# A change to a kernel

A Trainium2 kernel in raw Bass. Each change is traced through the code before it is run; then its result is given, and at the end why.

## The inputs

From the reference program:

~~~python
D_MODEL = 1024
BATCH = 1
SEQ = 1024
DEPTH = 1
N_META = 16
BLOCK = 128
WINDOW = 128
NORM_EPS = 1e-6
SWA_HEADS = 8
SWA_KV_HEADS = 2
SWA_HEAD_DIM = 64
SWA_GROUP = SWA_HEADS // SWA_KV_HEADS
SWA_WIDTH = SWA_HEADS * SWA_HEAD_DIM
SWA_KV_WIDTH = SWA_KV_HEADS * SWA_HEAD_DIM
MLA_HEADS = 8
MLA_Q_LORA = 256
MLA_KV_LORA = 128
MLA_NOPE_DIM = 64
MLA_ROPE_DIM = 32
MLA_V_DIM = 64
MLA_QK_DIM = MLA_NOPE_DIM + MLA_ROPE_DIM
MLA_WIDTH = MLA_HEADS * MLA_V_DIM
ROPE_THETA = 10000.0
MIX_WIDTH = SWA_WIDTH + MLA_WIDTH
IN_SIZES = (SWA_WIDTH, SWA_KV_WIDTH, SWA_KV_WIDTH, MLA_Q_LORA, MLA_KV_LORA, MLA_ROPE_DIM)
IN_WIDTH = SWA_WIDTH + 2 * SWA_KV_WIDTH + MLA_Q_LORA + MLA_KV_LORA + MLA_ROPE_DIM
N_EXPERTS = 32
TOP_K = 4
D_FF = 1024
SWIGLU_LIMIT = 7.0
SWIGLU_ALPHA = 1.702
MOE_BLOCK = 128
kernel_name = "hymba_swa_mla_moe_encoder_block"
_drawn_inputs = setup_inputs
def setup_inputs(seed: int = 0) -> dict:
    key = jax.random.key(seed)
    ks = jax.random.split(key, 24)
    f32 = jnp.float32
    def nrm(k, shape, scale):
        return jax.random.normal(k, shape, f32) * scale
    def gain(k, shape):
        return 1.0 + 0.05 * jax.random.normal(k, shape, f32)
    L = DEPTH
    return {
        "x": nrm(ks[0], (BATCH, SEQ, D_MODEL), 1.0),
        "meta_tokens": nrm(ks[1], (N_META, D_MODEL), 1.0),
        "attn_norm_g": gain(ks[2], (L, D_MODEL)),
        "w_in": nrm(ks[3], (L, D_MODEL, IN_WIDTH), D_MODEL ** -0.5),
        "swa_q_norm_g": gain(ks[4], (L, SWA_HEAD_DIM)),
        "swa_k_norm_g": gain(ks[5], (L, SWA_HEAD_DIM)),
        "swa_sink": nrm(ks[6], (L, SWA_HEADS), 0.5),
        "mla_q_lat_norm_g": gain(ks[7], (L, MLA_Q_LORA)),
        "w_mla_q_up": nrm(ks[8], (L, MLA_Q_LORA, MLA_HEADS * MLA_QK_DIM), MLA_Q_LORA ** -0.5),
        "mla_kv_lat_norm_g": gain(ks[9], (L, MLA_KV_LORA)),
        "w_mla_kv_up": nrm(ks[10], (L, MLA_KV_LORA, MLA_HEADS * (MLA_NOPE_DIM + MLA_V_DIM)), MLA_KV_LORA ** -0.5),
        "mla_q_norm_g": gain(ks[11], (L, MLA_QK_DIM)),
        "mla_k_norm_g": gain(ks[12], (L, MLA_QK_DIM)),
        "w_out": nrm(ks[13], (L, MIX_WIDTH, D_MODEL), MIX_WIDTH ** -0.5),
        "ffn_norm_g": gain(ks[14], (L, D_MODEL)),
        "router_w": nrm(ks[15], (L, D_MODEL, N_EXPERTS), D_MODEL ** -0.5),
        "router_b": nrm(ks[16], (L, N_EXPERTS), 0.01),
        "w_gate": nrm(ks[17], (L, N_EXPERTS, D_MODEL, D_FF), D_MODEL ** -0.5),
        "b_gate": nrm(ks[18], (L, N_EXPERTS, D_FF), 0.01),
        "w_up": nrm(ks[19], (L, N_EXPERTS, D_MODEL, D_FF), D_MODEL ** -0.5),
        "b_up": nrm(ks[20], (L, N_EXPERTS, D_FF), 0.01),
        "w_down": nrm(ks[21], (L, N_EXPERTS, D_FF, D_MODEL), D_FF ** -0.5),
        "b_down": nrm(ks[22], (L, N_EXPERTS, D_MODEL), 0.01),
    }
def setup_inputs(seed=0):
    import zlib
    import numpy as np
    out = dict(_drawn_inputs(seed))
    spreads = {}
    factors = {'swa_sink': 3.428,
     'mla_q_lat_norm_g': 3.522,
     'mla_q_norm_g': 3.163,
     'mla_k_norm_g': 3.238,
     'b_gate': 8.0,
     'b_up': 8.0,
     'b_down': 8.0,
     'swa_k_norm_g': 2.69}
    for name, (base, spread) in spreads.items():
        noise = np.random.default_rng([zlib.crc32(name.encode()), seed]).standard_normal(out[name].shape)
        drawn = base * np.exp(spread * noise) if base else spread * noise
        out[name] = __import__('jax').numpy.asarray(drawn.astype(out[name].dtype))
    for name, factor in factors.items():
        out[name] = (out[name] * factor).astype(out[name].dtype)
    return out
~~~

## The kernel

This version passes the check below. Parts that the changes do not touch are left out, as marked.

~~~python
from contextlib import ExitStack
import concourse.bass as bass
from concourse import mybir
F32 = mybir.dt.float32
I32 = mybir.dt.int32
U32 = mybir.dt.uint32
ALU = mybir.AluOpType
ACT = mybir.ActivationFunctionType
AX = mybir.AxisListType
P = 128
D = 1024
SEQ = 1024
# ... lines 13 to 16 left out
DC = D // P
# ... lines 18 to 27 left out
E, TOPK, FF = 32, 4, 1024
FC = FF // P
SLOTS = 176
WIDTHS = (124, 128, 132, 136, 144, 152, 160, SLOTS)
HALF = SLOTS // 2
GROUP = 8
ROUNDS = -(-SEQ // SLOTS)
MOST = (SEQ * TOPK - E) // SLOTS + E
BLOCKS = -(-MOST // GROUP) * GROUP
LEAST = -(-SEQ * TOPK // SLOTS)
# ... lines 38 to 62 left out
def project(nc, io, keep):
    with ExitStack() as ctx:
        m = Mem(nc, ctx)
        w_in = m.sb("w_in_sb", [P, DC, C_END])
        w_qup = m.sb("w_qup", [P, Q_LORA // P, MLA_HEADS * QK])
        w_kvup = m.sb("w_kvup", [P, MLA_HEADS * (NOPE + VD)])
        g_attn = m.sb("g_attn", [P, DC])
# ... lines 70 to 81 left out
        normT = m.sb("normT", [P, 2, DC, P])
# ... lines 83 to 108 left out
        ident = keep["ident"]
# ... lines 110 to 112 left out
        w_in_in = [m.sem(f"w_in_in{k}") for k in range(DC)]
        gains_set = m.sem("gains_set")
        gains_one = m.sem("gains_one")
        x_in = [m.sem(f"x_in{i}") for i in range(3)]
# ... lines 117 to 162 left out
        with nc.Block() as block:
            @block.sync
            def _(sp):
                def load_x(t):
# ... lines 167 to 169 left out
                    sp.dma_start(xt[0:rows(t), t % 3, :], src).then_inc(x_in[t % 3], 16)
                load_x(0)
                for k in range(DC):
# ... lines 173 to 183 left out
            def _(act):
                link = chain(act, act_own)
                with nc.allow_non_contiguous_dma(reason="gains to one per partition, a few KiB in all"):
                    act.dma_start(ident[:], io["ident"]).then_inc(ident_in, 16)
                    act.dma_start(g_attn[:], io["attn_norm_g"][0].rearrange("(k p) -> p k", p=P))\
                        .then_inc(g_attn_in, 16)
                def x_stats(t):
                    n = rows(t)
                    act.wait_ge(x_in[t % 3], 16 * (t // 3 + 1))
# ... lines 193 to 204 left out
                def job(t, name):
                    j, n = place[t, name], rows(t)
                    bank = job_bank[:, j % 3, :]
                    act.wait_ge(job_done, j + 1)
                    h = 4 * int(name[-1]) if name[-1] in "01" else 0
                    if name == "qpairs":
                        last = nc.scalar.activation(
                            swa_qT[:, :, cols(t)], bank.rearrange("p (j q) -> p j q", q=P),
                            ACT.Copy, scale=swa_g[:, 0:1])
                    elif name == "lats":
                        nc.scalar.copy(swa_kT[:, cols(t)], bank[:, 0:n])
                        a = 0 if t < MT else 2
                        last = nc.scalar.copy(latT[:, a:3, 0:n],
                                              bank.rearrange("p (j q) -> p j q", q=P)[:, 1 + a:4, 0:n])
                    elif name in ("kv0", "kv1"):
                        kv = bank.rearrange("p (h c) -> p h c", c=NOPE + VD)
                        nc.scalar.copy(k_raw[0:n, h:h + 4, 0:NOPE], kv[0:n, :, 0:NOPE])
                        last = nc.scalar.copy(mla_v[0:n, t, h:h + 4, :], kv[0:n, :, NOPE:NOPE + VD])
                    elif name in ("q0", "q1"):
                        last = nc.scalar.copy(q_raw[:, h:h + 4, :],
                                              bank[:, 0:4 * QK].rearrange("p (h c) -> p h c", c=QK))
                    elif name in ("kT0", "kT1"):
                        last = nc.scalar.copy(mla_kT[:, h:h + 4, cols(t)],
                                              bank.rearrange("p (h q) -> p h q", q=P)[0:QK, :, 0:n])
                    else:
                        last = nc.scalar.activation(
                            mla_qT[:, h:h + 4, cols(t)], bank.rearrange("p (h q) -> p h q", q=P)[0:QK, :, :],
# ... lines 232 to 281 left out
            def _(dve):
# ... lines 283 to 299 left out
                for k in range(DC):
# ... lines 301 to 389 left out
            def _(pe):
# ... lines 391 to 395 left out
                def transposes(t, name, parts):
                    bank = start_job(t, name)
                    n = rows(t)
                    for i, part in parts:
                        w = part.shape[-1]
                        last = nc.tensor.transpose(bank[0:w, i * P:i * P + n], part, ident[0:n, 0:n])
                    last.then_inc(job_done, 1)
                def proj_part(t, part):
# ... lines 404 to 407 left out
                    for k in range(DC):
                        last = nc.tensor.matmul(proj_bank[0:n, part, 0:c1 - c0], normT[:, t % 2, k, 0:n],
                                                w_in[:, k, c0:c1], start=(k == 0), stop=(k == DC - 1))
                    last.then_inc(proj_done, 1)
                def transpose_x(t):
                    n = rows(t)
                    pe.wait_ge(x_normed, t + 1)
                    for b, freed in ((0, normT_lo), (1, normT_hi)):
                        if t >= 1:
                            pe.wait_ge(freed, t)
                        for k in range(4):
                            c = (4 * b + k) * P
                            last = nc.tensor.transpose(xT_bank[:, b, k * P:k * P + n],
                                                       xt[0:n, t % 3, c:c + P], ident[0:n, 0:n])
                        last.then_inc(xT_done, 1)
                pe.wait_ge(ident_in, 16)
                transpose_x(0)
                for s in range(-1, MT + 1):
                    n = rows(max(s, 0))
                    if s + 1 <= MT:
                        pe.wait_ge(normT_lo, s + 2)
                        pe.wait_ge(normT_hi, s + 2)
                        if s == -1:
                            pe.wait_ge(w_scaled, DC)
# ... lines 432 to 440 left out
                    if s >= 0:
# ... lines 442 to 444 left out
                        for hf in range(2):
                            bank = start_job(s, f"kv{hf}")
                            nc.tensor.matmul(bank[0:n, :], latT[:, 2, 0:n], w_kvup[:, hf * 512:(hf + 1) * 512],
                                             start=True, stop=True).then_inc(job_done, 1)
                        for hf in range(2) if s < MT else ():
                            bank = start_job(s, f"q{hf}")
                            for k in range(2):
                                last = nc.tensor.matmul(bank[:, 0:4 * QK], latT[:, k, :],
# ... lines 453 to 469 left out
def attend(nc, io, keep):
    UNITS = MLA_HEADS + SWA_HEADS
    with ExitStack() as ctx:
        m = Mem(nc, ctx)
        w_out = m.sb("w_out_sb", [P, DC, D])
# ... lines 475 to 480 left out
        probsT = m.sb("probsT", [P, 2, DC, P])
# ... lines 482 to 497 left out
        mixedT = m.sb("mixedT", [P, DC, P])
# ... lines 499 to 505 left out
        ident = keep["ident"]
# ... lines 507 to 576 left out
        with nc.Block() as block:
# ... lines 578 to 598 left out
            def _(pool):
# ... lines 600 to 602 left out
                for b in range(LEAST + 1, BLOCKS + 1):
                    pool.dma_start(io["y"][b * SLOTS:(b + 1) * SLOTS, :].rearrange("(p j) d -> p (j d)", p=HALF),
# ... lines 605 to 735 left out
            def _(pe):
# ... lines 737 to 743 left out
                def scores(n):
                    t, i = divmod(n, UNITS)
                    j = at_fill["unit", n]
                    bank = score_bank[:, j % 2, :]
                    wait_fill_free(pe, j)
                    if i < MLA_HEADS:
                        for half in range(2):
                            last = nc.tensor.matmul(bank[:, half * 512:(half + 1) * 512], mla_qT[:, i, cols(t)],
                                                    mla_kT[:, i, half * 512:(half + 1) * 512], start=True, stop=True)
                    else:
                        g, pair = divmod(i - MLA_HEADS, PAIRS)
                        r = slice(g * HD, (g + 1) * HD)
                        for at, key, keys, _, _ in band_parts(t):
                            last = nc.tensor.matmul(bank[:, at:at + keys], swa_qT[r, pair, cols(t)],
                                                    swa_kT[r, key:key + keys], start=True, stop=True)
                    last.then_inc(scores_done, 1)
                def transpose_probs(n):
                    t, i = divmod(n, UNITS)
                    pe.wait_ge(exp_done, n + 1)
                    if i < MLA_HEADS:
                        if at_act["unit", n]:
                            pe.wait_ge(act_T_out, at_act["unit", n])
                        for k in range(4):
                            last = nc.tensor.transpose(act_bank[:, k * P:(k + 1) * P],
                                                       probs[:, n % 2, k * P:(k + 1) * P], ident[:])
# ... lines 769 to 771 left out
                    if i < MLA_HEADS:
                        for k in range(4):
                            last = nc.tensor.transpose(dve_bank[:, k * P:(k + 1) * P],
                                                       probs[:, n % 2, (4 + k) * P:(5 + k) * P], ident[:])
                    else:
                        for at, _, keys, _, slot in band_parts(t):
                            last = nc.tensor.transpose(dve_bank[0:keys, slot * P:(slot + 1) * P],
                                                       probs[:, n % 2, at:at + keys], ident[:])
                    last.then_inc(dve_T_done, 1)
                def values(n):
                    t, i = divmod(n, UNITS)
                    pe.wait_ge(dve_T_out, at_dve["unit", n] + 1)
                    if i < MLA_HEADS:
# ... lines 785 to 787 left out
                        for k in range(DC):
# ... lines 789 to 803 left out
                for n in range(TILES * UNITS + 8):
# ... lines 805 to 811 left out
                    if i == 9 and t < TILES:
                        pe.wait_ge(act_T_out, at_act["meta", t])
                        nc.tensor.transpose(act_bank[:, 0:P], meta_p[:], ident[:]).then_inc(act_T_done, 1)
# ... lines 815 to 822 left out
                    if i == 3 and t >= 1:
                        pe.wait_ge(swa_mixed, t)
                        pe.wait_ge(mla_mixed, t)
                        for bank, out, done, key, c0 in ((act_bank, act_T_out, act_T_done, at_act["mixed", t - 1], 0),
                                                         (dve_bank, dve_T_out, dve_T_done, at_dve["mixed", t - 1], 4)):
                            pe.wait_ge(out, key)
                            for k in range(4):
                                c = (c0 + k) * P
                                last = nc.tensor.transpose(bank[:, k * P:(k + 1) * P], mixed[:, c:c + P], ident[:])
                            last.then_inc(done, 1)
                    if i == 5 and t >= 1:
# ... lines 834 to 839 left out
                        for half in range(2):
                            for k in range(DC):
                                last = nc.tensor.matmul(score_bank[:, j % 2, half * 512:(half + 1) * 512],
                                                        mixedT[:, k, :], w_out[:, k, half * 512:(half + 1) * 512],
                                                        start=(k == 0), stop=(k == DC - 1))
                        last.then_inc(scores_done, 1)
def route(nc, io, keep):
    with ExitStack() as ctx:
        m = Mem(nc, ctx)
        w_router = m.sb("w_router", [P, DC, E])
# ... lines 850 to 861 left out
        normT = m.sb("normT_r", [P, 2, DC, P])
# ... lines 863 to 869 left out
        before = m.sb("before", [P, TILES + 1, E])
# ... lines 871 to 885 left out
        ident, gates, slot_i = keep["ident"], keep["gates"], keep["slot_i"]
# ... lines 887 to 912 left out
        with nc.Block() as block:
# ... lines 914 to 923 left out
            def _(pool):
# ... lines 925 to 930 left out
                for t in range(TILES):
                    for k in range(TOPK):
                        pool.indirect_dma_start(
# ... lines 934 to 936 left out
                            bounds_check=(BLOCKS + 1) * SLOTS - 1, oob_is_err=False).then_inc(scattered, 16)
# ... lines 938 to 965 left out
            def _(dve):
# ... lines 967 to 1021 left out
                for r in range(1, ROUNDS):
                    link(v.scalar_tensor_tensor(blocks[:], count_bank[:, 0:E], float(r * SLOTS), blocks[:],
# ... lines 1024 to 1026 left out
                link(v.tensor_scalar(first_slot[:], first_slot[:], float(SLOTS), float(SLOTS), ALU.mult, ALU.add))
# ... lines 1028 to 1043 left out
                link(v.scalar_tensor_tensor(filled[:], block_no[:], -float(SLOTS), filled[:], ALU.mult, ALU.add))
                link(v.tensor_scalar(filled[:], filled[:], -float(SLOTS), None, ALU.add))
                link(v.tensor_scalar(width_no[:], filled[:], float(WIDTHS[0]), None, ALU.is_gt))
                for width in WIDTHS[1:-1]:
                    link(v.scalar_tensor_tensor(width_no[:], filled[:], float(width), width_no[:],
                                                ALU.is_gt, ALU.add))
                link(v.tensor_scalar(owner[:], owner[:], float(E), float(len(WIDTHS)), ALU.is_ge, ALU.mult))
# ... lines 1051 to 1053 left out
            def _(pe):
                for t in range(TILES + 1):
                    if t < TILES:
                        pe.wait_ge(h_normed, t + 1)
                        for b, freed in ((0, normT_lo), (1, normT_hi)):
                            if t >= 1:
                                pe.wait_ge(freed, t)
                            for k in range(4):
                                c = (4 * b + k) * P
                                last = nc.tensor.transpose(xT_bank[:, b, k * P:(k + 1) * P],
                                                           normed[:, t % 2, c:c + P], ident[:])
                            last.then_inc(xT_done, 1)
                    if t >= 1:
# ... lines 1067 to 1072 left out
                        for k in range(DC):
                            last = nc.tensor.matmul(logit_bank[:, (t - 1) % 2, 0:E], normT[:, (t - 1) % 2, k, :],
                                                    w_router[:, k, :], start=(k == 0), stop=(k == DC - 1))
# ... lines 1076 to 1083 left out
def experts(nc, io, keep):
    with ExitStack() as ctx:
        m = Mem(nc, ctx)
        HF = FF // 2
        w_gate = m.sb("w_gate_sb", [P, 2, DC, HF])
        w_up = m.sb("w_up_sb", [P, 2, DC, HF])
        w_down = m.sb("w_down_sb", [P, 2, FC, D // 2])
        bias_rows = m.sb("bias_rows", [3 * FC, P])
        bias_gu = m.sb("bias_gu", [P, 2 * FC])
        bias_next = m.sb("bias_next", [P, FC])
        bias_down = m.sb("bias_down", [P, FC])
        slot_rows = m.sb("slot_rows", [HALF, 2], U32)
        x_rows = m.sb("x_rows", [HALF, 2, D])
        xT = m.sb("xT", [P, DC, SLOTS])
        g_in = m.sb("g_in", [P, 2, SLOTS])
        u_in = m.sb("u_in", [P, 2, SLOTS])
        sig = m.sb("sig", [P, 2, SLOTS])
        g_sig = m.sb("g_sig", [P, 2, SLOTS])
        hidden = m.sb("hidden", [P, FC, SLOTS])
        yT = m.sb("yT", [P, DC, SLOTS])
        y_rows = m.sb("y_rows", [HALF, 2, D])
        spare = m.sb("spare", [P, 8])
        g_bank = m.ps("g_bank", [P, 2, 512])
        u_bank = m.ps("u_bank", [P, 2, 512])
        act_bank = m.ps("act_bank_e", [P, 512])
        dve_bank = m.ps("dve_bank_e", [P, 512])
        down_bank = m.ps("down_bank", [P, 2, 512])
        ident = keep["ident"]
        gate_in = [m.sem(f"gate_in{i}") for i in range(2)]
        up_in = [m.sem(f"up_in{i}") for i in range(2)]
        down_in = [m.sem(f"down_in{i}") for i in range(2)]
        bias_in = m.sem("bias_in")
# ... lines 1116 to 1118 left out
        x_in = m.sem("x_in_e")
# ... lines 1120 to 1128 left out
        hidden_ready = m.sem("hidden_ready")
        down_done = m.sem("down_done")
        down_read = m.sem("down_read")
# ... lines 1132 to 1134 left out
        with nc.Block() as block:
            @block.sync
            def _(sp):
                def expert_of(b):
                    return sp.value_load(keep["owner_i"][0:1, bass.ds(b, 1)], min_val=0, max_val=E - 1)
                def load_biases(e):
                    for i, name in enumerate(("b_gate", "b_up", "b_down")):
                        sp.dma_start(bias_rows[i * FC:(i + 1) * FC, :],
                                     io[name][bass.ds(e, 1), :].rearrange("one (f p) -> (one f) p", p=P))\
                            .then_inc(bias_in, 16)
                def load(e, b=None):
                    for half in range(2):
                        c = slice(half * HF, (half + 1) * HF)
                        if b is not None:
                            sp.wait_ge(gu_done, b * FC + 4 * (half + 1))
# ... lines 1150 to 1152 left out
                    for half in range(2):
                        c = slice(half * HF, (half + 1) * HF)
                        if b is not None:
                            sp.wait_ge(down_done, b * DC + 4 * (half + 1))
                        sp.dma_start(w_down[:, half], io["w_down"][bass.ds(e, 1), :, c]
                                     .rearrange("one (k p) n -> p (one k) n", p=P)).then_inc(down_in[half], 16)
# ... lines 1159 to 1174 left out
            def _(pool):
                def gather(b):
                    pool.dma_start(slot_rows[:], io["slot_token_u"][bass.ds(b * SLOTS + SLOTS, SLOTS), :]
# ... lines 1178 to 1181 left out
                    for j in range(2):
                        pool.indirect_dma_start(
                            out=x_rows[:, j, :], out_offset=None, in_=io["rows"],
                            in_offset=bass.IndirectOffsetOnAxis(ap=slot_rows[:, j:j + 1], axis=0),
                            bounds_check=last_token, oob_is_err=False).then_inc(x_in, 16)
# ... lines 1187 to 1190 left out
                def store(b):
                    for out in y_out:
                        pool.wait_ge(out, b * 2 + 2)
                    pool.dma_start(io["y"][bass.ds(b * SLOTS, SLOTS), :].rearrange("(p j) d -> p j d", p=HALF),
# ... lines 1195 to 1209 left out
            def _(act):
                count = act.value_load(keep["blocks_i"][0:1, 0:1], min_val=1, max_val=BLOCKS)
                def x_copies(b):
                    for i in range(2):
                        act.wait_ge(x_done[0], b * 2 + (i + 1))
                        nc.scalar.copy(xT[:, 4 * i:4 * i + 2, :].rearrange("p k q -> p (k q)"),
                                       g_bank[:, i, 0:2 * SLOTS]).then_inc(x_out[0], 1)
                nc.scalar.copy(spare[:, 1:2], ident[:, 0:1]).then_inc(down_read, 2)
                nc.scalar.copy(spare[:, 0:1], ident[:, 0:1]).then_inc(y_out[0], 1)
                x_copies(0)
                def y_copy(turn, half):
                    act.wait_ge(y_done[0], turn * 2 + (2 - half))
                    nc.scalar.copy(y_rows[:, 0, half * 512:(half + 1) * 512], act_bank[0:HALF, :])\
                        .then_inc(y_out[0], 1)
                with act.Fori(0, BLOCKS // GROUP) as group:
                    with act.If(group * GROUP < count):
                        with act.Fori(0, GROUP) as turn:
                            b = act.snap(group * GROUP + turn)
                            with act.If(b < count):
                                for f in range(FC):
                                    act.wait_ge(g_ready, b * FC + (f + 1))
                                    nc.scalar.activation(sig[:, f % 2, :], g_in[:, f % 2, :], ACT.Sigmoid, scale=ALPHA)\
                                        .then_inc(sig_ready, 1)
                                    if f == 1:
                                        y_copy(b, 1)
                                x_copies(b + 1)
                                act.wait_ge(bias_set, b + 1)
                                for c in range(DC):
                                    act.wait_ge(down_done, b * DC + (c + 1))
                                    nc.scalar.activation(yT[:, c, :], down_bank[:, c % 2, 0:SLOTS], ACT.Identity,
                                                         bias=bias_down[:, c:c + 1]).then_inc(down_read, 1)
                                    if c == 5:
                                        act.wait_ge(y_stored, b * 16 + 16)
                                        y_copy(b, 0)
                        act.nop()
                y_copy(count, 1)
            @block.vector
            def _(dve):
                v = nc.vector
                count = dve.value_load(keep["blocks_i"][0:1, 0:1], min_val=1, max_val=BLOCKS)
                def x_copies(b):
                    for i in range(2):
                        dve.wait_ge(x_done[1], b * 2 + (i + 1))
                        if i == 0:
                            at = 2 * SLOTS
                            v.tensor_copy(bias_gu[:, 0:FC], u_bank[:, i, at:at + FC])
                            v.tensor_scalar(bias_gu[:, FC:2 * FC], u_bank[:, i, at + FC:at + 2 * FC], 1.0, None, ALU.add)
                            v.tensor_copy(bias_next[:], u_bank[:, i, at + 2 * FC:at + 3 * FC])
                        v.tensor_copy(xT[:, 4 * i + 2:4 * i + 4, :].rearrange("p k q -> p (k q)"),
                                      u_bank[:, i, 0:2 * SLOTS]).then_inc(x_out[1], 1)
                v.memset(spare[:, 2:3], 0.0).then_inc(gu_read, 2)
                v.memset(spare[:, 5:6], 0.0).then_inc(y_out[1], 1)
                v.memset(y_rows[:], 0.0)
                v.memset(yT[:], 0.0).then_inc(y_zero, 1)
                x_copies(0)
                def y_copy(turn, half):
                    dve.wait_ge(y_done[1], turn * 2 + (2 - half))
                    v.tensor_copy(y_rows[:, 1, half * 512:(half + 1) * 512], dve_bank[0:HALF, :])\
                        .then_inc(y_out[1], 1)
                with dve.Fori(0, BLOCKS // GROUP) as group:
                    with dve.If(group * GROUP < count):
                        with dve.Fori(0, GROUP) as turn:
                            b = dve.snap(group * GROUP + turn)
                            with dve.If(b < count):
                                dve.wait_ge(x_out[1], b * 2 + 2)
                                dve.wait_ge(down_read, b * DC + 2)
                                v.tensor_copy(bias_down[:], bias_next[:]).then_inc(bias_set, 1)
                                for f in range(FC + 1):
                                    if f < FC:
                                        dve.wait_ge(gu_done, b * FC + (f + 1))
                                        if f >= 2:
                                            dve.wait_ge(hidden_ready, b * FC + (f - 1))
                                        v.tensor_scalar(g_in[:, f % 2, :], g_bank[:, f % 2, 0:SLOTS], bias_gu[:, f:f + 1],
                                                        LIMIT, ALU.add, ALU.min).then_inc(g_ready, 1)
                                        v.tensor_scalar(u_in[:, f % 2, :], u_bank[:, f % 2, 0:SLOTS],
                                                        bias_gu[:, FC + f:FC + f + 1], 1.0 + LIMIT, ALU.add, ALU.min)\
                                            .then_inc(gu_read, 1)
                                    if f >= 1:
                                        s = f - 1
                                        dve.wait_ge(sig_ready, b * FC + f)
                                        v.tensor_tensor(g_sig[:, s % 2, :], g_in[:, s % 2, :], sig[:, s % 2, :], ALU.mult)\
                                            .then_inc(g_sig_ready, 1)
                                        dve.wait_ge(g_sig_ready, b * FC + f)
                                        v.scalar_tensor_tensor(hidden[:, s, :], u_in[:, s % 2, :], 1.0 - LIMIT, g_sig[:, s % 2, :],
                                                               ALU.max, ALU.mult).then_inc(hidden_ready, 1)
                                    if f == 2:
                                        y_copy(b, 1)
                                x_copies(b + 1)
                                dve.wait_ge(y_stored, b * 16 + 16)
                                y_copy(b, 0)
                        dve.nop()
# ... lines 1301 to 1310 stand in the diff
                            pe.wait_ge(gu_read, last_b * FC + (FC + 1 + i))
                        for c in range(2):
                            for j in range(2):
                                at, k = (2 * c + j) * HALF, 2 * x + c
                                last = nc.tensor.transpose(bank[:, i, at:at + HALF], x_rows[:, j, k * P:(k + 1) * P],
                                                           ident[0:HALF, 0:HALF])
                        if x == 1:
                            at = 2 * SLOTS
                            last = nc.tensor.transpose(bank[:, i, at:at + 3 * FC], bias_rows[:],
                                                       ident[0:3 * FC, 0:3 * FC])
                        last.then_inc(x_done[reader], 1)
                def transpose_y(turn, half):
                    banks = (act_bank, dve_bank)
                    read = turn * DC + (1 if half else 5)
                    pe.wait_ge(down_read, read)
                    for j in range(2):
                        pe.wait_ge(y_out[j], turn * 2 + (2 - half))
                    for k in range(4):
                        if k == 3:
                            pe.wait_ge(down_read, read + 1)
                        for j, bank in enumerate(banks):
                            last = nc.tensor.transpose(bank[0:HALF, k * P:(k + 1) * P],
                                                       yT[:, 4 * half + k, j * HALF:(j + 1) * HALF], ident[:])
                            if k == 3:
                                last.then_inc(y_done[j], 1)
                def products(b, width):
                    n = width // 2
                    def taken(ap):
                        return ap.rearrange("p (j s) -> p j s", j=2)[:, :, 0:n]
                    for out in x_out:
                        pe.wait_ge(out, b * 2 + 2)
                    for f in range(FC):
                        half, c = divmod(f, FC // 2)
                        if c == 0:
                            pe.wait_ge(gate_in[half], b * 16 + 16)
                            pe.wait_ge(up_in[half], b * 16 + 16)
                        pe.wait_ge(gu_read, b * FC + (f + 1))
                        for w, bank in ((w_gate, g_bank), (w_up, u_bank)):
                            for k in range(DC):
                                last = nc.tensor.matmul(taken(bank[:, f % 2, 0:SLOTS]),
                                                        w[:, half, k, c * P:(c + 1) * P], taken(xT[:, k, :]),
                                                        start=(k == 0), stop=(k == DC - 1))
                        last.then_inc(gu_done, 1)
# ... lines 1354 to 1379 stand in the diff
                        return
                    mid = (lo + hi) // 2
                    with pe.If_lt(width_no, mid):
                        choose(b, width_no, lo, mid)
                    with pe.Else():
                        choose(b, width_no, mid, hi)
                    pe.nop()
                transpose_x(0, None)
                pe.wait_ge(y_zero, 1)
                count = pe.value_load(keep["blocks_i"][0:1, 0:1], min_val=1, max_val=BLOCKS)
                this_no, next_no = pe.alloc_register("this_no"), pe.alloc_register("next_no")
                pe.load(next_no, keep["width_i"][0:1, 0:1])
                with pe.Fori(0, BLOCKS // GROUP) as group:
                    with pe.If(group * GROUP < count):
                        with pe.Fori(0, GROUP) as turn:
                            b = pe.snap(group * GROUP + turn)
                            with pe.If(b < count):
                                pe.reg_mov(this_no, next_no)
                                choose(b, this_no, 0, len(WIDTHS))
                        pe.nop()
                transpose_y(count, 1)
def combine(nc, io, keep):
    with ExitStack() as ctx:
        m = Mem(nc, ctx)
        picked = m.sb("picked_c", [P, TILES, TOPK, D])
        acc = keep["h"]
        rows_in = [m.sem(f"rows_in{t}") for t in range(TILES)]
        added = m.sem("added")
        summed = m.sem("summed")
        out_stored = m.sem("out_stored")
        with nc.Block() as block:
            @block.sync
            def _(sp):
                for t in range(TILES):
                    sp.wait_ge(summed, t + 1)
                    sp.dma_start(io["out"][0, t * P:(t + 1) * P, :], acc[:, t, :]).then_inc(out_stored, 16)
                sp.wait_ge(out_stored, 16 * TILES)
            @block.gpsimd
            def _(pool):
                for t in range(TILES):
                    for k in range(TOPK):
                        pool.indirect_dma_start(
                            out=picked[:, t, k, :], out_offset=None, in_=io["y"],
                            in_offset=bass.IndirectOffsetOnAxis(ap=keep["slot_i"][:, k, t:t + 1], axis=0),
                            bounds_check=(BLOCKS + 1) * SLOTS - 1, oob_is_err=False).then_inc(rows_in[t], 16)
            @block.vector
            def _(dve):
                for t in range(TILES):
                    dve.wait_ge(rows_in[t], 16 * TOPK)
                    for k in range(TOPK):
                        if k:
                            dve.wait_ge(added, (TOPK - 1) * t + k)
                        nc.vector.scalar_tensor_tensor(acc[:, t, :], picked[:, t, k, :],
                                                       keep["gates"][:, t, k:k + 1], acc[:, t, :],
                                                       ALU.mult, ALU.add).then_inc(added if k < TOPK - 1 else summed, 1)
def program(nc, io):
    with ExitStack() as ctx:
        m = Mem(nc, ctx)
        keep = {
            "ident": m.sb("ident_sb", [P, P]),
            "eps": m.sb("eps", [P, 1]),
            "act_own": m.sem("act_own_r"),
        }
        with nc.Block() as block:
            @block.vector
            def _(dve):
                nc.vector.memset(keep["eps"][:], EPS)
        with ExitStack() as attention:
            m = Mem(nc, attention)
            keep["swa_qT"] = m.sb("swa_qT", [P, PAIRS, SEQ])
            keep["swa_kT"] = m.sb("swa_kT", [P, KEYS])
            keep["swa_v"] = m.sb("swa_v", [P, MT + 1, SWA_KV * HD])
            keep["mla_qT"] = m.sb("mla_qT", [QK, MLA_HEADS, SEQ])
            keep["mla_kT"] = m.sb("mla_kT", [QK, MLA_HEADS, KEYS])
            keep["mla_v"] = m.sb("mla_v", [P, MT + 1, MLA_HEADS, VD])
            project(nc, io, keep)
            attend(nc, io, keep)
        m = Mem(nc, ctx)
        keep["h"] = m.sb("h_sb", [P, TILES, D])
        keep["gates"] = m.sb("gates", [P, TILES, TOPK])
# ... lines 1460 to 1466 left out
def constants():
# ... lines 1468 to 1474 left out
    half = ROPE // 2
# ... lines 1476 to 1486 left out
    return {
        "ident": np.eye(P, dtype=f),
# ... lines 1489 to 1497 left out
def kernel(**inputs):
# ... lines 1499 to 1512 left out
    io["y"] = nc.dram_tensor("expert_rows", ((BLOCKS + 1) * SLOTS, D), F32).ap()
    table = nc.dram_tensor("slot_token", ((BLOCKS + 2) * SLOTS, 1), I32).ap()
# ... lines 1515 to 1518 left out
~~~

## The check

Each version is built for the chip and then run in the instruction-level simulator with its race detector on. The run must end, and the outputs must be finite and agree with the reference within bounds. A version can fail by a data race, a semaphore race, a deadlock, NaN or inf, wrong values, a read of memory that it has not written, or a refusal by the build. The simulator fills memory that was never written with NaN and refuses most reads of bytes that still belong to an earlier tile.

## Change 1, to the kernel above

~~~diff
--- before.py
+++ after.py
@@ -1301,10 +1301,11 @@
                 y_copy(count, 1)
             @block.tensor
             def _(pe):
-                def transpose_x(b, last_b):
-                    pe.wait_ge(x_in, b * 32 + 32)
-                    pe.wait_ge(bias_in, b * 48 + 48)
-                    for x in range(4):
+                def transpose_x(b, last_b, which=range(4)):
+                    if 0 in which:
+                        pe.wait_ge(x_in, b * 32 + 32)
+                        pe.wait_ge(bias_in, b * 48 + 48)
+                    for x in which:
                         i, reader = divmod(x, 2)
                         bank = (g_bank, u_bank)[reader]
                         if reader == 0 and last_b is not None:
@@ -1354,26 +1355,29 @@
                         if f == 0:
                             transpose_y(b, 1)
                             pe.load(next_no, keep["width_i"][0:1, bass.ds(b + 1, 1)])
-                    transpose_x(b + 1, b)
-                    pe.wait_ge(hidden_ready, b * FC + (FC - 1))
-                    for c in range(DC):
+                    def down(c, ks):
                         half, c4 = divmod(c, DC // 2)
-                        if c4 == 0:
-                            pe.wait_ge(down_in[half], b * 16 + 16)
-                        pe.wait_ge(down_read, b * DC + (c + 1))
-                        for k in range(FC):
-                            if c == 0 and k == FC - 1:
-                                pe.wait_ge(hidden_ready, b * FC + FC)
+                        if ks[0] == 0:
+                            if c4 == 0:
+                                pe.wait_ge(down_in[half], b * 16 + 16)
+                            pe.wait_ge(down_read, b * DC + (c + 1))
+                        for k in ks:
+                            if c == 0 and k >= 4:
+                                pe.wait_ge(hidden_ready, b * FC + (k + 1))
                             last = nc.tensor.matmul(taken(down_bank[:, c % 2, 0:SLOTS]),
                                                     w_down[:, half, k, c4 * P:(c4 + 1) * P], taken(hidden[:, k, :]),
                                                     start=(k == 0), stop=(k == FC - 1))
-                        last.then_inc(down_done, 1)
+                        if ks[-1] == FC - 1:
+                            last.then_inc(down_done, 1)
+                    transpose_x(b + 1, b, (0, 1))
+                    pe.wait_ge(hidden_ready, b * FC + 4)
+                    down(0, range(4))
+                    transpose_x(b + 1, b, (2, 3))
+                    down(0, range(4, FC))
+                    for c in range(1, DC):
+                        down(c, range(FC))
                         if c == 4:
                             transpose_y(b, 0)
-                for bank in (g_bank, u_bank, down_bank):
-                    for i in range(2):
-                        nc.tensor.matmul(bank[:, i, WIDTHS[0] // 2:SLOTS], ident[:], ident[:, 0:SLOTS - WIDTHS[0] // 2],
-                                         start=True, stop=True)
                 def choose(b, width_no, lo, hi):
                     if hi - lo == 1:
                         products(b, WIDTHS[lo])
~~~

### Trace

1. The diff by hunk.
- `transpose_x` gains `which=range(4)`. The `x_in` and `bias_in` waits run only if 0 is in `which`. Banks `g_bank` and `u_bank`; semaphore `x_done`.
- In `products`, the down loop becomes `down(c, ks)`. `transpose_x(b + 1, b, ...)` is split into (0, 1) and (2, 3), around the first half of chunk 0. Waits on `hidden_ready` become finer. Bank `down_bank`; semaphores `down_in`, `down_read`, `down_done`.
- The loop `for bank in (g_bank, u_bank, down_bank)` of identity matmuls into columns `WIDTHS[0] // 2:SLOTS` is removed.

2. `transpose_x` with `which`. For x = 0..3, `divmod(x, 2)` gives (0, g), (0, u), (1, g), (1, u). The prologue call `transpose_x(0, None)` uses all four. The call with (0, 1) meets `x_in` at 32b + 64 and `bias_in` at 48b + 96 for block b + 1. Does the call with (2, 3) lack a needed wait? It reads the same `x_rows` and follows the first call on the PE, which has already passed the full count. The bias transpose is at x = 1, also in the first call. This is ordered.

3. Reuse of the g and u banks. The waits are `gu_read >= last_b * FC + (FC + 1 + i)`. `gu_read` begins at 2, so after block b's step f it is 8b + 3 + f. For i = 0 the wait is 8b + 9, met by f = 6, the last reader of slice 0. For i = 1 it is 8b + 10, met by f = 7. The VectorE g read precedes the u read that carries the increment, so one wait before x = 0 or x = 2 serves both banks, and x = 1 or x = 3 follows it. Both x = 0 and x = 2 are the first of their call, and both waits survive the split.

4. Can the split deadlock? At b = 0 the PE issues gate and up products to `gu_done` = 8, then x = 0, 1, then waits for `hidden_ready` 4. VectorE reaches hidden number 4 at f = 4, needing `sig_ready` 4 and `gu_done` 5, both available. Its `y_copy(0, 1)` at f = 2 needs `transpose_y(0, 1)`, issued after products f = 0. `down(0, range(4))` needs `down_read` 1; ScalarE's first copy gives 2. Then x = 2, 3 need `gu_read` 10, which VectorE posts at f = 7 without waiting on x = 2. The second half of chunk 0 needs `hidden_ready` 5, 6, 7, 8, the last at VectorE's f = 8. ScalarE's `x_copies(1)` waits for x = 0 then x = 2, after its eight sigmoids. `bias_set` 1 comes at the start of VectorE's block and needs `down_read` 2. No cycle is found. At b = 1 the same counts shift by 8 (`bias_set` by 1), with `down_read` at 10 after block 0 covering chunk 0's wait for 9. At the last block, count - 1, the x transposes still prefetch block count, as before.

5. `hidden` reads. Chunk 0, k = 0..3 follows `hidden_ready` 8b + 4; k = 4..7 each wait for 8b + k + 1. Chunks 1..7 come after 8b + 8. Does any matmul read a chunk early? For k = 4 the count 8b + 5 includes the write of s = 4; for k = 7 it is 8b + 8. None does.

6. The open accumulation group. `down(0, range(4))` starts with `start=(k == 0)` in `down_bank[:, 0]` and leaves it open while x = 2, 3 write slice 1 of `g_bank` and `u_bank`. Could those transposes clear its bits? The Trainium skill's PSUM page says that a first matmul clears bits over only the bank containing its output. Each slice is 512 fp32, which is one bank, so these are other banks. The group resumes with k = 4 and `start` false, and adds. `down_done` rises once per chunk, since `ks[-1] == 7` holds only for the second half or the full range; `down_in` is waited for at c = 0 and c = 4 where `ks[0] == 0`. The increments total 8 per block. The ScalarE reader waits for `down_done` 8b + 1, posted only after k = 7.

7. xT reuse. `x_copies(b + 1)` on ScalarE and VectorE waits for `x_done`, carried by transposes issued after all gate and up matmuls. The TensorE page states that matmuls complete in program order, so those reads of `xT` are over.

8. The removed initialisation. `taken` views 176 columns as (2, 88) and keeps `0:n` with n = width // 2. For width 124, n = 62: columns 0..61 and 88..149 are written; 62..87 and 150..175 are not. For width 128, n = 64: columns 64..87 and 152..175 are left. Only width 176 covers all.

9. Is `g_bank` or `u_bank` then read unwritten? The readers take `g_bank[:, f % 2, 0:SLOTS]`. The prologue `transpose_x(0, None)` writes `at = (2 * c + j) * HALF`, starting at 0, 88, 176 and 264, each 88 wide, so 0..351 in both slices of both banks. All 176 columns hold finite data first. Later blocks repeat this. For these two banks the removed matmuls were redundant.

10. Is `down_bank` covered the same way? No transpose targets it: `transpose_x` uses g and u, `transpose_y` uses `act_bank` and `dve_bank`. Its only printed remaining writer is the matmul into `taken(down_bank[:, c % 2, 0:SLOTS])`. The reader is `nc.scalar.activation(yT[:, c, :], down_bank[:, c % 2, 0:SLOTS], ACT.Identity, ...)`, all 176 columns. At b = 0, c = 0 with width 136 (n = 68), columns 68..87 and 156..175 of slice 0 have never been written under this name. c = 1 does the same in slice 1. `v.memset(yT[:], 0.0)` does not help, since yT is the destination. The removed matmuls wrote columns 62..175 of both slices, exactly these.

11. Could block 0 happen to have width 176? `width_no` counts thresholds 124..160 exceeded, so it takes more than 160 rows in block 0's expert. The mean is 1024 * 4 / 32 = 128 rows per expert, so a narrower width is much likelier; the actual count is not printed. A full-width first block would write both slices, as c alternates, and every later read would be covered.

12. What do the uncovered bytes hold? The eight banks were used under other names in earlier phases, or were never used. The simulator refuses most reads of the former, and has filled the latter with NaN. The values would land in padding rows of `y`, whose gather in `combine` uses only real slots, but the read itself comes first.

13. Weighing. The reordered PE schedule closes on its semaphores; its riskiest new point, the group held open over x = 2, 3, is closed by bank separation. The fault likely to be met is ScalarE's first read of `down_bank` beyond the columns written by a narrow block 0. It does not depend on timing, only on the expert's row count. The forecast is a refused or uninitialised read in the first block of `experts`.

Verdict before the run: it reads memory that it has not written, or goes out of bounds (chance of passing: 8 in 100).

### Result

The version read memory that it had not written, or went out of bounds.

~~~text
RuntimeError: Attempt to read data for psum tensor down_bank (id: 17) accessed memory that's potentially conflicting with
  - mla_bank (line 53, 
~~~

## Trying a fix

Steps 8, 10 and 12 found it. The message names `down_bank` on bytes conflicting with `mla_bank`, likely an earlier phase's tensor; the text is cut after "line 53". A repair must restore the `down_bank` matmuls into `WIDTHS[0] // 2:SLOTS`; step 9 clears `g_bank` and `u_bank`.

~~~diff
--- before.py
+++ after.py
@@ -1379,4 +1379,7 @@
                         if c == 4:
                             transpose_y(b, 0)
+                for i in range(2):
+                    nc.tensor.matmul(down_bank[:, i, WIDTHS[0] // 2:SLOTS], ident[:], ident[:, 0:SLOTS - WIDTHS[0] // 2],
+                                     start=True, stop=True)
                 def choose(b, width_no, lo, hi):
                     if hi - lo == 1:
~~~

The two matmuls give columns 62 to 175 of both `down_bank` slices finite values, and the narrowest product writes columns 0 to 61, so ScalarE's read of 176 columns is covered at every width. They precede all products on TensorE and carry no semaphore, so no count moves. The remaining risk is a second fault in the split `down` schedule that the first refusal hid; its waits close on recount. Chance of passing: 90 in 100.

The patched version passed the check.

The run confirms that restoring only the `down_bank` matmuls is enough, and so that `g_bank` and `u_bank` need none, as step 9 argued. The word "must" before the diff is too strong: any other write of the uncovered columns ordered before ScalarE's first read would also meet the rule. It was not run on a chip. The patch cures the fault, since every column read has now been written under the name `down_bank`. It gives up only the `down_bank` part of the removal and keeps the chunk-0 split and the two-part `transpose_x`; no other place needs mending.

## Why change 1 failed

The rule is the check's own: it refuses most reads of bytes that still belong to an earlier tile, ScalarE's read here among them. Before the change, the start-up matmuls into columns 62 to 175 of both slices gave `down_bank` its own values wherever a narrow product leaves a gap.

On a chip the read would take whatever those bytes held. The stale values would stay in the padding slots, since `transpose_y` gives each slot its own row of `y`. That `combine` never picks those rows depends on `slot_i`, whose computation is left out. This was not run on a chip.

The trace in hindsight. Steps 8 to 10 decided it: the width-limited write, the 176-column read and the lost initialisation. Step 10 has one false phrase: the removed matmuls "wrote columns 62..175 of both slices, exactly these". They wrote 114 columns per slice, which include the 40 uncovered at width 136 but also 62..67 and 88..155. The finding is unaffected.

The result settles step 12's alternative: the refused bytes belonged to an earlier name and were not never-written ones. It also answers step 11's doubt, since a full-width first block would have covered each slice before the first read of that slice. Step 12's remark that `combine` uses only real slots rests on left-out lines.

The trace named no second fault, and the patched version, which keeps the reordered PE schedule, showed none. Its pass bears out step 9 as well, with no initialising matmul into `g_bank` or `u_bank`.

To carry over. When a change removes an initialising write to a buffer, compare what the remaining writes ordered before each read cover together, at their narrowest, with what that read takes, for each buffer separately: here the transposes covered `g_bank` and `u_bank` but nothing covered `down_bank`.
